# A change to a kernel

A Trainium2 kernel in raw Bass. Each change is traced through the code before it is run; then its result is given, and at the end why.

## The inputs

From the reference program:

~~~python
D_MODEL = 1024
BATCH = 1
SEQ = 512
DEPTH = 2
HEAD_DIM = 64
ROT_DIM = HEAD_DIM // 4
ROPE_THETA = 500000.0
A_GROUPS = ((128, 1), (512, 4), (2048, 16))
A_HEADS = 8
B_HEADS = D_MODEL // (2 * HEAD_DIM)
D_FF = ((8 * D_MODEL // 3 + 255) // 256) * 256
CONV_WIDTH = 3
Q_BLOCK = 128
N_A_LAYERS = DEPTH // 2
N_B_LAYERS = DEPTH - N_A_LAYERS
NORM_EPS = 1e-6
SUBLN_EPS = 1e-5
NEG_INF = -1e30
kernel_name = "yoco_dilated_diffattn_convffn_block"
~~~

The reference program's inputs, by name, type and shape:

~~~text
x: float32 [1, 512, 1024]
c: float32 [1, 1024]
positions: int32 [1, 512]
mod_mix_w: float32 [2, 1024, 3072]
mod_mix_b: float32 [2, 3072]
mod_ffn_w: float32 [2, 1024, 3072]
mod_ffn_b: float32 [2, 3072]
norm_pre_mix: float32 [2, 1024]
norm_post_mix: float32 [2, 1024]
norm_pre_ffn: float32 [2, 1024]
norm_post_ffn: float32 [2, 1024]
ffn_w_gate: float32 [2, 1024, 2816]
ffn_w_up: float32 [2, 1024, 2816]
ffn_conv_w: float32 [2, 3, 2816]
ffn_conv_b: float32 [2, 2816]
ffn_w_down: float32 [2, 2816, 1024]
a_w_qkv: float32 [1, 1024, 4608]
a_w_o: float32 [1, 512, 1024]
kv_norm: float32 [1024]
kv_mod_w: float32 [1024, 2048]
kv_mod_b: float32 [2048]
b_w_k: float32 [1024, 1024]
b_w_v: float32 [1024, 1024]
b_w_q: float32 [1, 1024, 1024]
b_lambda_q1: float32 [1, 64]
b_lambda_k1: float32 [1, 64]
b_lambda_q2: float32 [1, 64]
b_lambda_k2: float32 [1, 64]
b_subln: float32 [1, 128]
b_w_o: float32 [1, 1024, 1024]
~~~

## The kernel

This version passes the check below. Parts that the changes do not touch are left out, as marked.

~~~python
import math
from contextlib import ExitStack
import numpy as np
import concourse.bass as bass
from concourse import mybir
F32 = mybir.dt.float32
F32R = mybir.dt.float32r
BF16 = mybir.dt.bfloat16
I32 = mybir.dt.int32
ALU = mybir.AluOpType
ACT = mybir.ActivationFunctionType
AX = mybir.AxisListType
P = 128
# ... lines 14 to 27 left out
        self.stream, self.k, self.step, self.before = stream, k, step, before
class Count:
    def __init__(self, eng):
        self.eng, self.n, self.turn, self.per = eng, {}, None, {}
    def _number(self, sig, ahead, more):
# ... lines 33 to 38 left out
        return sig.sems[event % sig.k], (self.turn * (per // sig.k * sig.step) + value if per else value)
    def done(self, sig, ahead=0):
        return self._number(sig, ahead, 1)
    def here(self, sig, ahead=0):
        event = self.n.get(sig.stream, 0) + ahead
        return sig.sems[event % sig.k], sig.step
# ... lines 45 to 47 left out
    def passed(self, stream, events=1):
        self.n[stream] = self.n.get(stream, 0) + events
# ... lines 50 to 71 left out
def yoco_trunk(nc, x, c, positions, mod_mix_w, mod_mix_b, mod_ffn_w, mod_ffn_b,
# ... lines 73 to 76 left out
    _, T, D = x.shape
    FF = ffn_w_gate.shape[2]
    DT = D // P
    FT = FF // P
    NT = T // P
    A_INNER = a_w_o.shape[1]
    PAIRS = A_INNER // P
# ... lines 84 to 90 left out
    MIX, FFN, KV = (0, 3 * DT), (6 * DT, 9 * DT), 12 * DT
# ... lines 92 to 94 left out
    CONV = 4 * FT
    with ExitStack() as ctx:
        def sb(name, shape, dt=F32, where=ctx):
            return where.enter_context(nc.sbuf_tensor(name, shape, dt))
        x_tok = sb("x_tok", [P, NT, D])
# ... lines 100 to 112 left out
        cosT = sb("cosT", [P, T])
        sinT = sb("sinT", [P, T])
# ... lines 115 to 121 left out
        small = sb("small", [P, 32])
# ... lines 123 to 133 left out
        FREQ, RMASK, RKEEP, RSIGN, SUBLN, NEGLAM, SUBG = range(7)
# ... lines 135 to 157 left out
        with ExitStack() as start_mem:
# ... lines 159 to 165 left out
            lams = sb("lams", [1, 8], F32, start_mem)
# ... lines 167 to 181 left out
        rdiag = macc[:, NT:2 * NT, :]
# ... lines 183 to 197 left out
        ps = pb("ps", [P, 8, T])
# ... lines 199 to 221 left out
        t_free = signal("t_free", "tjob", 2)
# ... lines 223 to 264 left out
        full_front = signal("full_front", "norm")
        full_back = signal("full_back", "norm")
# ... lines 267 to 289 left out
        lam_summed = signal("lam_summed", "lam_summed")
        lam_exped = signal("lam_exped", "lam_exped")
        lam_ready = signal("lam_ready", "lam_ready")
        angles_ready = signal("angles_ready", "angles_ready")
        sines_ready = signal("sines_ready", "sines_ready")
        tables_ready = signal("tables_ready", "tables_ready")
# ... lines 296 to 304 left out
        KINDS = [(g, w) for g in range(3) for w in (1, 0)]
        VECS, TABLES, ROWS = 6, 7, 6
# ... lines 307 to 313 stand in the diff
            first = P if n == 1 else 0
            return slice(first, first + (n + 1) * P)
# ... lines 316 to 324 left out
        def tile_cols(j):
            return slice(j * P, (j + 1) * P)
# ... lines 327 to 335 left out
        def _(sp):
            at = Count(sp)
            def load(src, cols=P):
                sp.wait_ge(*at.done(lo_ready, -3))
                k = src.shape[1]
                dst = raw[:, at.at("chunk", 3), 0:k * cols].rearrange("p (k n) -> p k n", n=cols)
                sp.dma_start(dst, src).then_inc(*at.here(w_landed))
# ... lines 343 to 350 left out
            sp.dma_start(x_tok[:], x[0].rearrange("(t p) d -> p t d", p=P)).then_inc(*at.here(x_landed))
            def load_values(g, n):
                sp.wait_ge(*at.done(lo_ready, -3))
                first, cols = (g * 3 + 2) * A_INNER, value_cols(g)
# ... lines 355 to 358 left out
            def load_last_values(c):
                sp.wait_ge(*at.done(lo_ready, -3))
                for g in (1, 2):
                    first = (g * 3 + 2) * A_INNER + (PAIRS - 1) * P
                    src = a_w_qkv[0][4 * c * P:(4 * c + 4) * P, first:first + P].rearrange("(k p) n -> p k n", p=P)
                    dst = raw[:, at.at("chunk", 3), :].rearrange("p (k g n) -> p k g n", k=4, g=2)[:, :, g - 1, :]
                    if g == 1:
                        sp.dma_start(dst, src).then_inc(*at.here(v_landed))
                    else:
                        sp.dma_start(dst, src).then_inc(*at.here(w_landed))
                at.passed("chunk")
                at.passed("vchunk")
            for half in range(2):
                for j in range(4 * half, 4 * half + 4):
                    col, k0 = half * 4 * P + (D if j % 4 > 1 else 0), j % 2 * (D // 2)
                    sp.dma_start(mstart[:, j], mod_mix_w[0][k0:k0 + D // 2, col:col + 4 * P].rearrange("(k p) n -> p k n", p=P)).then_inc(mods_landed[j].sems[0], 16)
# ... lines 375 to 415 left out
            for t in range(NT):
                sp.wait_ge(*at.done(x_new))
                sp.dma_start(out[0][t * P:(t + 1) * P, :], x_tok[:, t, :]).then_inc(*at.here(stored))
# ... lines 419 to 422 left out
        def _(pe):
# ... lines 424 to 449 left out
            def job():
                pe.wait_ge(*at.done(t_free, -2))
# ... lines 452 to 481 left out
            def enter(sources, order):
                norms = len(set(order))
                banks, slots = [], []
                for b in range(3):
                    pe.wait_ge(*at.done(acc_free, b - 3))
                    banks.append(acc[(at.n.get("bank", 0) + b) % 3])
                    slots.append((at.n.get("chunk", 0) + b) % 3)
                def half(b, h, k0=0, k1=DT):
                    cols = slice(2 * P * h, 2 * P * h + 2 * P)
                    hi, lo = sources[b]
                    for k in range(k0, k1):
                        mm = product(banks[b][:, cols], (slots[b], slice(k * P, (k + 1) * P)), hi(k)[:, cols], lo(k)[:, cols],
                                     k == 0, k == DT - 1)
                    return mm
                for h in range(2):
                    seen = -1
                    for n, b in enumerate((0, 2, 1) if norms > 1 else (0, 1, 2)):
                        if order[b] > seen:
                            seen = order[b]
                            pe.wait_ge(*at.done(n_ready, norms * h + seen))
                        if h == 0:
                            pe.wait_ge(*at.done(lo_ready, b))
                        last = norms > 1 and b == 2 and h == 1
                        mm = half(b, h, 0, DT - 1 if last else DT)
                        if h == 0 and n == 0:
                            turn_x(2)
                            turn_x(3)
                        if h == 1 and not last:
                            mm.then_inc(*at.here(chunk_used, b))
                if norms > 1:
                    half(2, 1, DT - 1, DT).then_inc(*at.here(chunk_used, 2))
                at.passed("norm", 2 * norms)
                at.passed("tok", NT)
# ... lines 515 to 526 stand in the diff
                def operands(k, b=0):
                    if gated:
                        pe.wait_ge(*at.done(g_ready, k))
                    pe.wait_ge(*at.done(lo_ready, b))
                def spreads():
                    if turn_last is not None:
# ... lines 533 to 535 left out
                    pe.wait_ge(*at.done(t_free, -2))
                    pe.wait_ge(*at.done(t_free, -1))
# ... lines 538 to 552 left out
                for t in range(NT):
                    for b in range(3):
# ... lines 555 to 557 left out
                        if t == NT - 1:
                            mm.then_inc(*at.here(chunk_used, b))
                            if b == 1 and norms:
                                turn_x(0)
# ... lines 562 to 565 left out
                if norms:
                    turn_x(1)
# ... lines 568 to 573 left out
            def turn_rows(n, r):
                bank = job()
                job_done(pe.transpose(bank[:, 0:n], rows[0:n, r, :], identf[0:n, 0:n]))
            turn_rows(NVEC, 0)
            pe.wait_ge(*at.done(table_landed, TABLES - 1))
            turn_rows(NMOD, 1)
            pe.wait_ge(*at.done(rope_rows))
            pe.wait_ge(*at.done(row_landed, ROWS - 1))
            bank = job()
# ... lines 583 to 590 stand in the diff
                job_done(pe.matmul(bank[:, 0:1], onesf[0:1, :], lams[0:1, 4:5], start=True, stop=True))
            def shift_columns(j):
                bank = job()
                pe.wait_ge(*at.done(mods_landed[j]))
                for n in range(4):
                    for k in range(DT // 2):
                        ins = pe.matmul(bank[:, n:n + 1], mstart[:, j, k, tile_cols(n)], csil[:, k:k + 1],
# ... lines 598 to 602 left out
            def values_chunk(g, c, between=None):
                pe.wait_ge(*at.done(lo_ready))
                slot = at.at("chunk", 3)
                if g == 0 and c in (0, 2):
                    for k in (2 * c, 2 * c + 1):
                        pe.wait_ge(*at.done(h_ready, k))
                        w = slice(k % 2 * value_cols(g), (k % 2 + 1) * value_cols(g))
                        for t in range(NT):
                            for n, (a, b) in enumerate(((hhi, whi), (hhi, wlo), (hlo, whi))):
                                mm = pe.matmul(ps[:, t, 0:value_cols(g)], a[:, k, tile_cols(t)], b[:, slot, w], start=(k == 0 and n == 0), stop=False)
                    mm.then_inc(*at.here(chunk_used))
                    at.passed("chunk")
                    return
                if g == 0:
                    pe.wait_ge(*at.done(h_ready, 2 * c + 1))
                for t in range(NT):
                    if t == 2 and between is not None:
                        between()
                    if g and c == 0:
                        pe.wait_ge(*at.done(v_out, t - NT))
                        if g == 1 and t < 2:
                            pe.wait_ge(*at.done(pair_free, t - 2))
                    for k in (2 * c, 2 * c + 1):
                        w = slice(k % 2 * value_cols(g), (k % 2 + 1) * value_cols(g))
                        for n, (a, b) in enumerate(((hhi, whi), (hhi, wlo), (hlo, whi))):
                            mm = pe.matmul(ps[:, t, 0:value_cols(g)], a[:, k, tile_cols(t)], b[:, slot, w], start=(k == 0 and n == 0), stop=(k == DT - 1 and n == 2))
                    if c == DT // 2 - 1 and t < NT - 1:
                        mm.then_inc(*at.here(v_ready))
                        at.passed("vtok")
                mm.then_inc(*at.here(chunk_used))
                at.passed("chunk")
                if c == DT // 2 - 1:
                    at.passed("vout", NT)
            def pair_columns(first, n):
                at.passed("mod", 2 * n)
                pe.wait_ge(*at.done(m_summed, -1))
                columns_of([macc[:, 2 * ((first + j) % 4) + half, :] for j in range(n) for half in range(2)])
            pe.wait_ge(*at.done(x_scaled, 1))
            pe.wait_ge(*at.done(x_scaled_too, 1))
            for k in range(DT):
                if k >= 4:
                    pe.wait_ge(*at.done(z_out, k - 4))
                for t in range(NT):
                    ins = pe.transpose(ps[:, START_BANKS[k % 4], tile_cols(t)], xn0[:, t, tile_cols(k)], identf[:])
                ins.then_inc(*at.here(xn_turned, k))
            start_sums(0)
            keep_warm(WARM_SUMS, ps[:, 2, :])
            values_chunk(0, 0)
# ... lines 651 to 656 stand in the diff
            at.passed("h", DT)
            def part(half):
                h = tiles(hhi, hlo)
# ... lines 660 to 676 left out
            def attend_pair(proj, pair):
                def group_scores(hh, g, cls, passes):
                    r = slice(hh * HEAD_DIM, (hh + 1) * HEAD_DIM)
                    for n in passes:
                        q, k = ((qhi, khi0), (qhi, klo0), (qlo, khi0))[n]
                        keys = slice(0, T) if g == 0 else tile_cols(cls)
                        out_ = pair_scores[:, 2 * hh, :] if g == 0 else pair_scores[:, 1, tile_cols(2 * hh + g - 1)]
                        mm = pe.matmul(out_, q[r, g, tile_cols(cls)], k[r, g, keys], start=(n == 0 and (g == 0 or (g, hh) == (1, 1))),
# ... lines 685 to 702 left out
                def values(p, hh, back):
                    pe.wait_ge(*at.done(t_free, back))
                    pe.wait_ge(*at.done(t_free, back + 1))
# ... lines 706 to 820 left out
            def output_of_a():
# ... lines 822 to 829 left out
                pe.wait_ge(*at.done(t_free, -2))
                products(early, 0)
                products(early, 1)
                pe.wait_ge(*at.done(t_free, -1))
# ... lines 834 to 872 left out
            def values_b(g, c, ts):
                slot = at.at("chunk", 3) if g or c == 3 else (at.n["chunk"] + c) % 3
                for t in ts:
                    if g and c == 0:
                        pe.wait_ge(*at.done(v_out, t - NT))
                    for k in (2 * c, 2 * c + 1):
                        w = slice(k % 2 * T, k % 2 * T + T)
                        for n, (a, b) in enumerate(((khi, whi), (khi, wlo), (klo, whi))):
                            mm = pe.matmul(ps[:, V_BANKS[t], :], a[:, k, tile_cols(t)], b[:, slot, w], start=(k == 0 and n == 0), stop=(k == DT - 1 and n == 2))
# ... lines 882 to 898 left out
            def enter_b():
                pe.wait_ge(*at.done(n_ready, 0))
# ... lines 901 to 909 stand in the diff
                at.passed("chunk", 3)
                pe.wait_ge(*at.done(lo_ready))
# ... lines 912 to 930 left out
                for b in (-1, -2):
                    pe.wait_ge(*at.done(t_free, b))
                pe.wait_ge(*at.done(v_out, -1))
                at.passed("norm", 4)
                at.passed("tok", NT)
                at.passed("tokx", NT)
            def scores_b(head, group):
# ... lines 938 to 942 left out
                banks = score_banks(head, group)
# ... lines 944 to 966 left out
            def values_of(head, group, jobs=1):
# ... lines 968 to 970 left out
                for j, n in enumerate(GROUPS[group]):
                    first = unit_cols(n).start // P
# ... lines 973 to 1060 left out
        def _(act):
# ... lines 1062 to 1074 left out
            def job_ready():
                act.wait_ge(*at.done(t_ready))
                return turned[at.at("tjob", 2)]
            def job_read(ins):
                ins.then_inc(*at.here(t_free))
                at.passed("tjob")
# ... lines 1081 to 1085 left out
            def token_stage(kt, buffers, norms, diags=False, split_ahead=0):
                full = buffers[1]
# ... lines 1088 to 1094 left out
                def split_next():
                    if norms:
                        at.passed("chunk")
                        split_head()
                        split[0] += 1
# ... lines 1100 to 1105 left out
                def square_x(t):
# ... lines 1107 to 1109 left out
                    act.activation(junk(1), x_tok[:, t, :], ACT.Square, scale=D ** -0.5,
                                   accum_out=X_SUM[:, t:t + 1]).then_inc(*at.here(x_summed, t))
                def fronts(pair, norm, ahead=0):
                    pre, shift = norm[1:]
                    act.wait_ge(*at.done(x_turned, 2 * pair + 1))
# ... lines 1115 to 1121 stand in the diff
                    hi, slot = norm[0], at.n.get("norm", 0) % 2
                    for half, made in enumerate((full_front, full_back)):
                        act.wait_ge(*at.done(made))
                        ks = slice(half * DT // 2, (half + 1) * DT // 2)
                        act.activation(hi[:, ks, pair * 2 * P:(pair + 1) * 2 * P], full[:, slot, ks, :], ACT.Copy).then_inc(*at.here(n_hi))
                        at.passed("nhi")
                    at.passed("norm")
                if not norms:
                    for t in range(NT):
                        square_y(t)
                else:
                    square_y(0)
                    square_x(0)
                    square_y(1)
                    square_y(2)
                    square_x(1)
# ... lines 1138 to 1154 stand in the diff
                at.passed("ydone", NT - 1)
            act.dma_start(rows[C_ROW:C_ROW + DT, 0, :], c_rows).then_inc(*at.here(vec_landed))
            for dst, src in ((PRE_MIX, norm_pre_mix), (POST_MIX, norm_post_mix), (PRE_FFN, norm_pre_ffn), (POST_FFN, norm_post_ffn)):
                act.dma_start(rows[dst:dst + 2 * DT, 0, :], src.rearrange("l (r n) -> (l r) n", n=P)).then_inc(*at.here(vec_landed))
            act.dma_start(rows[KVN:KVN + DT, 0, :], kv_norm.rearrange("(r n) -> r n", n=P)).then_inc(*at.here(vec_landed))
            for j, v in enumerate((b_lambda_q1, b_lambda_q2, b_lambda_k1, b_lambda_k2)):
# ... lines 1161 to 1169 left out
            act.wait_ge(*at.done(t_free))
            act.activation(EXPC, vcol[:, C_ROW:C_ROW + DT], ACT.Exp, scale=-1.0).then_inc(*at.here(c_exped))
            at.passed("tjob", 2)
            act.wait_ge(*at.done(x_landed))
            for t in range(NT):
                act.activation(junk(0), x_tok[:, t, :], ACT.Square, scale=D ** -0.5,
# ... lines 1176 to 1183 stand in the diff
                at.passed("x_scaled")
            for k in range(DT):
                if k == 4:
                    split_head(0)
# ... lines 1188 to 1193 stand in the diff
                if whole:
                    act.wait_ge(*at.done(h_ready, k - 3))
                    act.activation(tmp[:, k % 3, :], z0[:, k, :], ACT.Identity, scale=gain, bias=shift)
                act.activation(hhi[:, k, :], z0[:, k, :], ACT.Identity, scale=gain, bias=shift).then_inc(*at.here(h_hi, k))
            def values_chunk(g, c):
                if c == DT // 2 - 1:
                    for t in range(NT):
                        act.wait_ge(*at.done(v_ready if t < NT - 1 else chunk_used))
                        act.activation(vA[:, g, t, 0:value_cols(g)], ps[:, t, 0:value_cols(g)], ACT.Copy).then_inc(*at.here(v_out))
                        if t < NT - 1:
                            at.passed("vtok")
                        at.passed("vout")
                at.passed("chunk")
                split_head()
# ... lines 1208 to 1210 left out
            h_head(2, True)
            h_head(3, True)
            split_head(2)
# ... lines 1214 to 1226 stand in the diff
                ins = act.activation(masks[:, start:start + 2 * P], near[:], ACT.Copy)
                if cls < CLASSES:
                    act.activation(masks[:, start + 2 * P:start + 6 * P], score_mask0(cls), ACT.Copy)
            ins.then_inc(*at.here(masks_laid))
            def read_head_of_o(dst, natural, scale=None):
                bank = job_ready()
                src = classed(bank[:]) if natural is not None else bank[:]
                func = dict(func=ACT.Copy) if scale is None else dict(func=ACT.Copy, scale=scale)
                act.activation(dst, src, **func).then_inc(*at.here(s_chain))
# ... lines 1236 to 1406 left out
            def head_of(kind, head):
                dst = (qk_odd if head % 2 else qk_even)[2 if kind else 0]
                act.wait_ge(*at.done(roped))
                at.passed("rope")
                act.activation(dst[:], qkB1[:, kind, :], ACT.Copy, **(dict() if kind else dict(scale=SCORE_SCALE))).then_inc(*at.here(qk_hi))
# ... lines 1412 to 1426 left out
            def out_b(head, group):
                act.wait_ge(*at.done(b_pv, 3 * head + group))
                for j, n in enumerate(GROUPS[group]):
                    act.activation(oraw[:, n, :], ps[:, 6, tile_cols(j)], ACT.Copy, scale=rden[:, n, 0:1]).then_inc(*at.here(b_out, 4 * head + n))
# ... lines 1431 to 1437 left out
            def head_of_out(head):
                act.wait_ge(*at.done(b_turned))
                act.activation(ohi1[:, head, :], ps[:, 5, :], ACT.Copy, scale=small[:, SUBG:SUBG + 1]).then_inc(*at.here(s_chain))
# ... lines 1441 to 1501 left out
        def _(dve):
            at = Count(dve)
            def chain(ins):
                ins.then_inc(*at.here(v_chain))
                dve.wait_ge(*at.done(v_chain))
                at.passed("vchain")
            def split_rest(ahead=2):
                slot = (at.n.get("chunk", 0) + ahead) % 3
                dve.wait_ge(*at.done(hi_ready, ahead))
                head = whi[:, slot, :].bitcast(F32)
                dve.tensor_tensor(wlo[:, slot, :], raw[:, slot, :], head, ALU.subtract).then_inc(*at.here(lo_ready, ahead))
            def job_ready():
                dve.wait_ge(*at.done(t_ready))
                return turned[at.at("tjob", 2)]
            def job_read(ins):
                ins.then_inc(*at.here(t_free))
                at.passed("tjob")
            def gain_diagonal(set_, half, diag):
                gains = postg[:, set_ * DT + 4 * half:set_ * DT + 4 * half + 4]
                dve.tensor_tensor(diag.rearrange("p (a b) -> p a b", a=4),
                                  identf[:].rearrange("p (a b) -> p a b", a=1).to_broadcast([P, 4, P]),
                                  gains.rearrange("p (a b) -> p a b", b=1).to_broadcast([P, 4, P]),
                                  ALU.mult).then_inc(*at.here(diag_ready))
# ... lines 1525 to 1530 left out
            def token_stage(kt, buffers, norms, late=None, split_ahead=0):
                u, full = buffers
                for k in range(split_ahead, kt - 3):
                    at.passed("chunk")
                    split_rest()
                    if late is not None:
                        late(k)
                split = [0]
                def split_next():
                    if norms:
                        at.passed("chunk")
                        split_rest()
                        split[0] += 1
                def gained(t):
# ... lines 1545 to 1547 left out
                    dve.tensor_tensor(u[:, t % 2, :], token_bank(t).rearrange("p a n -> p (a n)"), gb[:], ALU.mult).then_inc(*at.here(u_ready, t))
                def added(t):
                    dve.wait_ge(*at.done(u_ready, t))
                    dve.wait_ge(*at.done(y_rms, t))
                    dve.scalar_tensor_tensor(x_tok[:, t, :], u[:, t % 2, :], Y_RMS[:, t:t + 1], x_tok[:, t, :],
                                             ALU.mult, ALU.add).then_inc(*at.here(x_new, t))
                def backs(pair, norm, ahead=0):
                    pre, shift = norm[2:]
                    dve.wait_ge(*at.done(x_turned, 2 * pair + 1))
# ... lines 1557 to 1563 stand in the diff
                def rests(pair, norm):
                    hi, lo = norm[:2]
                    slot = at.n.get("norm", 0) % 2
                    for half in range(2):
                        dve.wait_ge(*at.done(n_hi))
                        at.passed("nhi")
                        if half:
                            dve.wait_ge(*at.done(full_back))
                        ks, cols = slice(half * DT // 2, (half + 1) * DT // 2), slice(pair * 2 * P, (pair + 1) * 2 * P)
                        ins = dve.tensor_tensor(lo[:, ks, cols], full[:, slot, ks, :], hi[:, ks, cols].bitcast(F32), ALU.subtract)
                    ins.then_inc(*at.here(n_ready))
                    at.passed("norm")
                dve.wait_ge(*at.done(t_free, -2))
                dve.wait_ge(*at.done(t_free, -1))
                if not norms:
                    for t in range(NT):
                        gained(t)
                        added(t)
                else:
                    gained(0)
                    added(0)
                    gained(1)
                    added(1)
                    gained(2)
# ... lines 1588 to 1603 stand in the diff
                at.passed("ydone", NT - 1)
            def mod_columns(col, n):
                bank = job_ready()
                job_read(dve.tensor_tensor(modc[:, bass.ds(col, n)], bank[:, 0:n], bcol[:, bass.ds(col, n)], ALU.add))
            def mod_half(sums, pair, half):
# ... lines 1609 to 1611 left out
                for k in range(DT // 2):
                    src, factor = mraw[:, slot, k, :], csil[:, half * DT // 2 + k:half * DT // 2 + k + 1]
                    if half == 0 and k == 0:
                        ins = dve.tensor_scalar(sum_, src, factor, None, ALU.mult)
                    else:
                        if k == 0:
                            dve.wait_ge(*at.done(m_summed, -1))
                        ins = dve.scalar_tensor_tensor(sum_, src, factor, sum_, ALU.mult, ALU.add)
# ... lines 1620 to 1623 left out
            def pre_scale(set_, col, gain):
                chain(dve.scalar_tensor_tensor(presc[:, set_ * DT:(set_ + 1) * DT], modc[:, col + DT:col + 2 * DT], 1.0,
                                               vcol[:, gain:gain + DT], ALU.add, ALU.mult))
            def post_gain(set_, col, gain):
                chain(dve.tensor_tensor(postg[:, set_ * DT:(set_ + 1) * DT], modc[:, col + 2 * DT:col + 3 * DT],
                                        vcol[:, gain:gain + DT], ALU.mult))
            dve.wait_ge(*at.done(consts_ready))
            for col, sig in enumerate((exped, o_out, g_ready, m_summed, m_summed)):
                dve.memset(marks[:, col:col + 1], 0.0).then_inc(*at.here(sig))
# ... lines 1633 to 1643 left out
            def read_columns(dst, n):
                bank = job_ready()
                job_read(dve.tensor_copy(dst, bank[:, 0:n]))
            read_columns(vcol[:], NVEC)
            dve.wait_ge(*at.done(c_exped))
            chain(dve.tensor_scalar(EXPC, EXPC, 1.0, None, ALU.add))
            chain(dve.reciprocal(EXPC, EXPC))
            dve.tensor_tensor(csil[:], vcol[:, C_ROW:C_ROW + DT], EXPC, ALU.mult).then_inc(*at.here(c_ready))
            dve.wait_ge(*at.done(c_ready))
            def lambda_sums():
                dve.wait_ge(*at.done(row_landed, ROWS - 1))
                chain(dve.tensor_tensor(lamr[0:1, 0:2, :], lamr[0:1, 0:2, :], lamr[0:1, 2:4, :], ALU.mult))
                dve.tensor_reduce(lams[0:1, 0:2], lamr[0:1, 0:2, :], AX.X, ALU.add).then_inc(*at.here(lam_summed))
            def lambda_value():
                dve.wait_ge(*at.done(lam_exped))
                chain(dve.tensor_tensor(lams[0:1, 5:6], lams[0:1, 3:4], lams[0:1, 2:3], ALU.subtract))
                dve.tensor_scalar(lams[0:1, 4:5], lams[0:1, 5:6], -LAM_INIT, None, ALU.add).then_inc(*at.here(lam_ready))
            def scale_last_tokens():
                dve.wait_ge(*at.done(x_scale))
# ... lines 1663 to 1669 stand in the diff
                    src, row = mstart[:, j, k, :], j % 2 * (DT // 2) + k
                    if first and k == 0:
                        ins = dve.tensor_scalar(sum_, src, csil[:, row:row + 1], None, ALU.mult)
                    else:
# ... lines 1674 to 1679 stand in the diff
                bank = job_ready()
                col = MIX[0] + 4
                job_read(dve.tensor_tensor(modc[:, col:col + 4], bank[:, 0:4], bcol[:, col:col + 4], ALU.add))
            def sums_read(half):
                bank = job_ready()
                if not half:
                    bank = ps[:, 3, :]
                col, gain = MIX[0] + 4 * half, MIX[0] + DT + 4 * half
                if half:
                    dve.wait_ge(*at.done(t_free, -1))
                dve.tensor_tensor(modc[:, col:col + 4], (modc if half else bcol)[:, col:col + 4], bank[:, 0:4], ALU.add)
                job_read(dve.tensor_tensor(modc[:, gain:gain + 4], bank[:, 4:8], bcol[:, gain:gain + 4], ALU.add))
                dve.wait_ge(*at.done(t_free, -1))
                dve.scalar_tensor_tensor(presc[:, 4 * half:4 * half + 4], modc[:, gain:gain + 4], 1.0,
                                         vcol[:, PRE_MIX + 4 * half:PRE_MIX + 4 * half + 4], ALU.add, ALU.mult).then_inc(*at.here(m_known, half))
            def h_rest(k, whole):
                if not whole:
                    gain, shift = presc[:, k:k + 1], modc[:, MIX[0] + k:MIX[0] + k + 1]
                    dve.wait_ge(*at.done(m_known, k // 4))
                    if k >= 3:
                        dve.wait_ge(*at.done(h_ready, k - 3))
                    chain(dve.tensor_scalar(tmp[:, k % 3, :], z0[:, k, :], gain, shift, ALU.mult, ALU.add))
# ... lines 1702 to 1719 stand in the diff
            part2 = math.floor((two_pi - part1) * 2 ** 20) / 2 ** 20
            part3 = two_pi - part1 - part2
            rounder = 1.5 * 2 ** 23
            limit = 3.1415925
            chain(dve.tensor_copy(k0, posi[:]))
            chain(dve.tensor_scalar(a0, k0, small[:, FREQ:FREQ + 1], None, ALU.mult))
            chain(dve.tensor_scalar(k0, a0, 1.0 / two_pi, rounder, ALU.mult, ALU.add))
# ... lines 1727 to 1746 stand in the diff
            dve.tensor_scalar(ang[:, 0:2, :], ang[:, 0:2, :], limit, -limit, ALU.min, ALU.max).then_inc(*at.here(angles_ready))
            dve.wait_ge(*at.done(diffs_ready))
# ... lines 1749 to 1761 stand in the diff
            dve.wait_ge(*at.done(tables_ready))
            partner = [(i + ROT_HALF) % (2 * ROT_HALF) if i < 2 * ROT_HALF else i for i in range(32)]
            def rope(dst, bank, free, ahead=0):
                part, whole = tmp[:, 0, :], tmp[:, 1, :]
                dve.wait_ge(*at.done(chunk_used, ahead))
                dve.wait_ge(*at.done(roped, -1))
                dve.tensor_tensor(whole, bank, cosT[:], ALU.mult)
                dve.stream_shuffle(part, bank, partner).then_inc(*at.here(free))
                dve.wait_ge(*at.done(free))
                chain(dve.tensor_tensor(part, part, sinT[:], ALU.mult))
                dve.tensor_tensor(dst, part, whole, ALU.add).then_inc(*at.here(roped))
                at.passed("rope")
            def rest_of_qk(s):
                g, kind = KINDS[s]
                dve.wait_ge(*at.done(qk_heads))
                if kind:
                    ins = dve.tensor_tensor(klo0[:, g, :], qkB[:, 2 * g + 1, :], khi0[:, g, :].bitcast(F32), ALU.subtract)
                else:
                    ins = dve.scalar_tensor_tensor(qlo[:, g, :], qkB[:, 2 * g, :], SCORE_SCALE, qhi[:, g, :].bitcast(F32),
                                                   ALU.mult, ALU.subtract)
# ... lines 1782 to 1789 left out
            def pair_columns(first, n):
                mod_columns(mod_column(first), 2 * n)
# ... lines 1792 to 1795 left out
            def rest_of_chunk():
                at.passed("chunk")
                split_rest()
            def values_chunk(step):
                rest_of_chunk()
                mod_halves(V_HALVES[step])
                if step in (7, 10):
                    pair_columns(0 if step == 7 else 2, 2)
            for step in range(1, 4):
                values_chunk(step)
            def first_pair():
                for s in range(6):
                    g, kind = KINDS[s]
                    rope_chunk(s)
                    rest_of_chunk()
                    rest_of_qk(s)
                dve.wait_ge(*at.done(masks_laid))
            def attend_pair(proj, pair):
                def maxima(p):
                    dve.wait_ge(*at.done(ps_ready, p))
                    for hh in range(2):
                        dve.tensor_tensor_reduce(head_prob(p, hh, proj), head_scores(hh), head_mask(p, hh), -1.0, 3e38,
                                                 ALU.add, ALU.min, nmax[:, hh, p % 2:p % 2 + 1]).then_inc(*at.here(maxed, 2 * p + hh))
# ... lines 1819 to 1861 left out
                else:
# ... lines 1863 to 1880 left out
                    dve.wait_ge(*at.done(t_free, -1))
# ... lines 1882 to 1904 left out
            def ffn(layer, pairs, start, gain):
                def tap(t, ft):
                    col = layer * CONV + t * FT + ft
                    return convc[:, col:col + 1]
                def feature_tile(ft):
                    bank = acc[at.at("bank", 3)]
                    dve.wait_ge(*at.done(tap_ready))
                    for t, shift in ((1, 1), (0, 2)):
                        conv = tmp[:, 0, shift:T]
                        ins = dve.scalar_tensor_tensor(conv, bank[:, 0:T - shift], tap(t, ft), conv, ALU.mult, ALU.add)
# ... lines 1915 to 1929 left out
                    dve.tensor_tensor(tmp[:, 2, :], bank, tmp[:, 1, :], ALU.mult).then_inc(*at.here(acc_free))
# ... lines 1931 to 1938 left out
                    if ft == SPREADS[0] - 1:
                        if layer:
                            dve.wait_ge(*at.done(t_free, -1))
# ... lines 1942 to 1955 left out
            dve.wait_ge(*at.done(t_free, -1))
# ... lines 1957 to 1960 left out
            def rest_of(kind, head):
                qh, ql, kh, kl = qk_odd if head % 2 else qk_even
                dve.wait_ge(*at.done(qk_hi))
                if kind:
                    ins = dve.tensor_tensor(kl[:], qkB1[:, 1, :], kh[:].bitcast(F32), ALU.subtract)
                else:
                    ins = dve.scalar_tensor_tensor(ql[:], qkB1[:, 0, :], SCORE_SCALE, qh[:].bitcast(F32), ALU.mult, ALU.subtract)
# ... lines 1968 to 1981 left out
            def join_b(head, n):
# ... lines 1983 to 1989 left out
                dve.scalar_tensor_tensor(one, two, mixf[:], one, ALU.mult, ALU.add).then_inc(*at.here(joined, 4 * head + n))
            def rest_of_out(head):
                dve.wait_ge(*at.done(s_chain))
                at.passed("schain")
                dve.scalar_tensor_tensor(olo1[:, head, :], ps[:, 5, :], small[:, SUBG:SUBG + 1], ohi1[:, head, :].bitcast(F32),
                                         ALU.mult, ALU.subtract).then_inc(*at.here(b_read))
# ... lines 1996 to 2042 left out
            dve.wait_ge(*at.done(t_free, -1))
# ... lines 2044 to 2048 left out
        def _(pool):
            at = Count(pool)
            def chain(ins):
                ins.then_inc(*at.here(g_chain))
                pool.wait_ge(*at.done(g_chain))
                at.passed("gchain")
# ... lines 2055 to 2071 left out
            def rms(dst, sums, at_):
                dst, sums = dst[:, at_], sums[:, at_]
# ... lines 2074 to 2079 left out
            def token_stage(norms):
# ... lines 2081 to 2083 left out
                def of_x(t):
                    pool.wait_ge(*at.done(x_summed, t))
                    chain(rms(X_RMS, X_SUM, slice(t, t + 1)))
                    pool.tensor_scalar(rdiag[:, t, :], identf[:], X_RMS[:, t:t + 1], None, ALU.mult).then_inc(*at.here(x_rms, t))
# ... lines 2088 to 2107 left out
            def ffn(layer):
                def fetch_pair(pair):
                    w, first = ((mod_ffn_w[1], -DT) if layer else (mod_mix_w[1], 0) if pair < 12 else
# ... lines 2111 to 2154 left out
~~~

## The check

Each version is built for the chip and then run in the instruction-level simulator with its race detector on. The run must end, and the outputs must be finite and agree with the reference within bounds. A version can fail by a data race, a semaphore race, a deadlock, NaN or inf, wrong values, a read of memory that it has not written, or a refusal by the build. The simulator fills memory that was never written with NaN and refuses most reads of bytes that still belong to an earlier tile. The race detector takes semaphore waits and drains, with what follows from them, as order. Queue order serves between TensorE's matmuls and transposes, except in the row-tile case below; on another engine it does not order a compute instruction's write after an earlier compute instruction's read, whatever the distance. It also counts as data races, when nothing orders them, two engines on one PSUM bank and 32-partition quadrant, reads included; two matmuls from different row tiles of one tiling mode into one bank and quadrant; and two Pool instructions in which different Q7 cores both read or both write the same 16 partitions, the cores being counted from each operand's start partition. A wait on an engine's compute instruction covers its earlier compute instructions. Most reads of SBUF or PSUM bytes last written under another tensor's name are refused, padding included.

## Change 1, to the kernel above

~~~diff
--- before.py
+++ after.py
@@ -307,7 +307,9 @@
         V_HALVES = (0, 0, 1, 1, 1, 1, 2, 2, 1, 1, 2, 0)
         GROUPS = ((0, 1), (2,), (3,))
         START_BANKS = (4, 7, 0, 1)
-        V_BANKS = (2, 3, 4, 7)
+        V_BANKS = (4, 7, 2, 3)
+        def turned_banks(pair, norms):
+            return (0, 1, 5, 6) if pair and norms == 2 else range(4 * pair, 4 * pair + 4)
         def score_banks(head, group):
             return (2, 3) if (head + group) % 2 == 0 else (4, 7)
         def unit_cols(n):
@@ -515,12 +517,13 @@
                 at.passed("tokx", NT)
                 at.passed("chunk", 3)
                 at.passed("bank", 3)
-            def turn_x(t):
+            def turn_x(t, norms=1):
+                banks = turned_banks(t // 2, norms)
                 pe.wait_ge(*at.done(u_ready, t | 1))
                 pe.wait_ge(*at.done(x_rms, t))
                 for k in range(DT):
                     col = (k % 2) * 2 * P + (t % 2) * P
-                    ins = pe.matmul(ps[:, t // 2 * 4 + k // 2, col:col + P], x_tok[:, t, tile_cols(k)], rdiag[:, t, :],
+                    ins = pe.matmul(ps[:, banks[k // 2], col:col + P], x_tok[:, t, tile_cols(k)], rdiag[:, t, :],
                                     start=True, stop=True)
                 ins.then_inc(*at.here(x_turned, t))
             def token_stage(hi, lo, kt, diags=None, gated=False, norms=True, turn_last=None, lead=1):
@@ -583,8 +586,6 @@
             for j in range(5):
                 ins = pe.matmul(bank[:, j:j + 1], row1[0:1, j, :], onesf[0:1, 0:1], start=True, stop=True)
             job_done(ins)
-            for r in (2, 3):
-                turn_rows(CONV, r)
             def lambda_column():
                 pe.wait_ge(*at.done(lam_ready))
                 bank = job()
@@ -651,6 +652,8 @@
             lambda_column()
             shift_columns(4)
             values_chunk(0, 1, lambda: start_sums(1))
+            for r in (2, 3):
+                turn_rows(CONV, r)
             keep_warm(WARM_START, ps[:, 4, :])
             values_chunk(0, 2)
             values_chunk(0, 3)
@@ -901,9 +904,11 @@
                 for c in range(3):
                     pe.wait_ge(*at.done(lo_ready, c))
                     values_b(0, c, (0, 1))
-                    if c == 0:
-                        turn_x(2)
-                        turn_x(3)
+                    if c == 1:
+                        pe.wait_ge(*at.done(full_front, 1))
+                        pe.wait_ge(*at.done(full_back, 1))
+                        turn_x(2, 2)
+                        turn_x(3, 2)
                 pe.wait_ge(*at.done(n_ready, 2))
                 for c in range(3):
                     values_b(0, c, (2, 3)).then_inc(*at.here(chunk_used, c))
@@ -1115,7 +1120,7 @@
                     act.wait_ge(*at.done(n_ready, ahead - 2))
                     slot = (at.n.get("norm", 0) + ahead) % 2
                     for k in range(DT // 2):
-                        ins = act.activation(full[:, slot, k, :], ps[:, 4 * pair + k // 2, k % 2 * 2 * P:k % 2 * 2 * P + 2 * P], ACT.Identity,
+                        ins = act.activation(full[:, slot, k, :], ps[:, turned_banks(pair, len(norms))[k // 2], k % 2 * 2 * P:k % 2 * 2 * P + 2 * P], ACT.Identity,
                                              scale=presc[:, pre * DT + k:pre * DT + k + 1], bias=modc[:, shift + k:shift + k + 1])
                     ins.then_inc(*at.here(full_front, ahead))
                 def heads(pair, norm):
@@ -1138,17 +1143,19 @@
                     split_next()
                     square_y(3)
                     square_x(2)
-                    for n, norm in enumerate(norms):
-                        fronts(0, norm, n)
+                    fronts(0, norms[0])
                     heads(0, norms[0])
+                    if len(norms) > 1:
+                        split_next()
+                        fronts(0, norms[1])
                     square_x(3)
-                    for norm in norms[1:]:
-                        heads(0, norm)
                     split_next()
-                    split_next()
-                    for n, norm in enumerate(norms):
-                        fronts(1, norm, n)
+                    if len(norms) > 1:
+                        heads(0, norms[1])
+                    else:
+                        split_next()
                     for norm in norms:
+                        fronts(1, norm)
                         heads(1, norm)
                     at.passed("tokx", NT)
                 at.passed("tok", NT)
@@ -1176,8 +1183,6 @@
                                accum_out=X_SUM[:, t:t + 1]).then_inc(*at.here(x_squared))
                 act.wait_ge(*at.done(x_squared))
                 at.passed("x_squared")
-            act.wait_ge(*at.done(lam_summed))
-            act.activation(lams[0:1, 2:4], lams[0:1, 0:2], ACT.Exp).then_inc(*at.here(lam_exped))
             act.wait_ge(*at.done(x_scale))
             for t in range(2):
                 act.activation(xn0[:, t, :], x_tok[:, t, :], ACT.Copy, scale=X_RMS[:, t:t + 1]).then_inc(*at.here(x_scaled))
@@ -1188,6 +1193,8 @@
                 act.wait_ge(*at.done(xn_turned, k))
                 act.activation(classed(z0[:, k, :]), by_class(ps[:, START_BANKS[k % 4], :]), ACT.Copy).then_inc(*at.here(z_out, k))
             at.passed("tjob", 7)
+            act.wait_ge(*at.done(lam_summed))
+            act.activation(lams[0:1, 2:4], lams[0:1, 0:2], ACT.Exp).then_inc(*at.here(lam_exped))
             def h_head(k, whole):
                 gain, shift = presc[:, k:k + 1], modc[:, MIX[0] + k:MIX[0] + k + 1]
                 act.wait_ge(*at.done(m_known, k // 4))
@@ -1214,13 +1221,13 @@
             values_chunk(0, 0)
             for k in range(4, DT):
                 h_head(k, False)
+            for c in range(1, DT // 2):
+                values_chunk(0, c)
+            at.passed("h", DT)
             act.wait_ge(*at.done(angles_ready))
             for dst, j in ((sinT, 0), (cosT, 1)):
                 act.activation(classed(dst[:]), by_class(ang[:, j, :]), ACT.Sin).then_inc(*at.here(sines_ready))
                 at.passed("sines_ready")
-            for c in range(1, DT // 2):
-                values_chunk(0, c)
-            at.passed("h", DT)
             act.wait_ge(*at.done(masks_ready))
             for cls in range(CLASSES + 1):
                 start = cls * 6 * P
@@ -1557,7 +1564,7 @@
                     dve.wait_ge(*at.done(n_ready, ahead - 2))
                     slot = (at.n.get("norm", 0) + ahead) % 2
                     for k in range(DT // 2, DT):
-                        ins = dve.tensor_scalar(full[:, slot, k, :], ps[:, 4 * pair + k // 2, k % 2 * 2 * P:k % 2 * 2 * P + 2 * P],
+                        ins = dve.tensor_scalar(full[:, slot, k, :], ps[:, turned_banks(pair, len(norms))[k // 2], k % 2 * 2 * P:k % 2 * 2 * P + 2 * P],
                                                 presc[:, pre * DT + k:pre * DT + k + 1], modc[:, shift + k:shift + k + 1],
                                                 ALU.mult, ALU.add)
                     ins.then_inc(*at.here(full_back, ahead))
@@ -1588,16 +1595,21 @@
                     added(2)
                     split_next()
                     gained(3)
-                    for n, norm in enumerate(norms):
-                        backs(0, norm, n)
-                    added(3)
+                    backs(0, norms[0])
+                    if len(norms) > 1:
+                        rests(0, norms[0])
+                        added(3)
+                        split_next()
+                        backs(0, norms[1])
+                        split_next()
+                        rests(0, norms[1])
+                    else:
+                        added(3)
+                        rests(0, norms[0])
+                        split_next()
+                        split_next()
                     for norm in norms:
-                        rests(0, norm)
-                    split_next()
-                    split_next()
-                    for n, norm in enumerate(norms):
-                        backs(1, norm, n)
-                    for norm in norms:
+                        backs(1, norm)
                         rests(1, norm)
                     at.passed("tokx", NT)
                 at.passed("tok", NT)
@@ -1663,7 +1675,7 @@
                 for t in (2, 3):
                     dve.tensor_scalar(xn0[:, t, :], x_tok[:, t, :], X_RMS[:, t:t + 1], None, ALU.mult).then_inc(*at.here(x_scaled_too))
                     at.passed("x_scaled_too")
-            def start_tile(j, dst, first, number=None):
+            def start_tile(j, dst, first, number=None, after_two=None):
                 sum_ = macc0[:, dst:dst + 4, :].rearrange("p a n -> p (a n)")
                 dve.wait_ge(*at.done(mods_landed[j]))
                 for k in range(DT // 2):
@@ -1674,6 +1686,8 @@
                         ins = dve.scalar_tensor_tensor(sum_, src, csil[:, row:row + 1], sum_, ALU.mult, ALU.add)
                     if number is None or k < DT // 2 - 1:
                         chain(ins)
+                    if k == 1 and after_two is not None:
+                        after_two()
                 if number is not None:
                     ins.then_inc(*at.here(m0_summed, number))
             def shift_read():
@@ -1702,18 +1716,38 @@
                 dve.wait_ge(*at.done(h_hi, k))
                 dve.tensor_tensor(hlo[:, k, :], tmp[:, k % 3, :], hhi[:, k, :].bitcast(F32), ALU.subtract).then_inc(*at.here(h_ready, k))
             start_tile(0, 0, True)
+            start_tile(1, 0, False, 0, scale_last_tokens)
+            start_tile(2, 4, True)
+            start_tile(3, 4, False, 1)
             lambda_sums()
             read_columns(bcol[:], NMOD)
             read_columns(small[:, 0:5], 5)
-            start_tile(1, 0, False, 0)
             dve.wait_ge(*at.done(t_free, -1))
             chain(dve.tensor_scalar(small[:, SUBG:SUBG + 1], small[:, SUBLN:SUBLN + 1], 1.0 - LAM_INIT, None, ALU.mult))
+            split_rest(0)
+            dve.wait_ge(*at.done(t_free, -2))
+            sums_read(0)
+            h_rest(0, False)
+            h_rest(1, True)
+            split_rest(1)
+            start_tile(5, 0, True, 2)
+            lambda_value()
+            h_rest(2, True)
+            h_rest(3, True)
+            start_tile(6, 4, True)
+            start_tile(7, 4, False, 3)
+            split_rest(2)
+            bank = job_ready()
+            job_read(dve.tensor_copy(small[:, NEGLAM:NEGLAM + 1], bank[:, 0:1]))
+            shift_read()
+            sums_read(1)
+            for k in range(4, DT):
+                h_rest(k, False)
+            at.passed("chunk")
+            split_rest()
+            at.passed("h", DT)
             read_columns(convc[:, 0:CONV], CONV)
             read_columns(convc[:, CONV:2 * CONV], CONV)
-            scale_last_tokens()
-            lambda_value()
-            start_tile(2, 4, True)
-            start_tile(3, 4, False, 1)
             a0, a1, k0 = ang[:, 0, :], ang[:, 1, :], ang[:, 2, :]
             two_pi = 2.0 * math.pi
             part1 = 6.28125
@@ -1727,20 +1761,8 @@
             chain(dve.tensor_scalar(k0, k0, -rounder, None, ALU.add))
             for part in (part1, part2, part3):
                 chain(dve.scalar_tensor_tensor(a0, k0, -part, a0, ALU.mult, ALU.add))
-            split_rest(0)
-            dve.wait_ge(*at.done(t_free, -4))
-            sums_read(0)
-            h_rest(0, False)
-            h_rest(1, True)
-            split_rest(1)
-            start_tile(5, 0, True, 2)
-            bank = job_ready()
-            job_read(dve.tensor_copy(small[:, NEGLAM:NEGLAM + 1], bank[:, 0:1]))
-            h_rest(2, True)
-            h_rest(3, True)
-            start_tile(6, 4, True)
-            start_tile(7, 4, False, 3)
-            split_rest(2)
+            at.passed("chunk")
+            split_rest()
             chain(dve.tensor_scalar(a1, a0, math.pi / 2, None, ALU.add))
             chain(dve.tensor_scalar(k0, a1, limit, -two_pi, ALU.is_gt, ALU.mult))
             chain(dve.tensor_tensor(a1, a1, k0, ALU.add))
@@ -1749,13 +1771,6 @@
             diffs = tmp[:, 3, 0:P].bitcast(I32)
             chain(dve.tensor_single_scalar(diffs, diffs, 3, ALU.bitwise_and))
             dve.tensor_scalar(near[:, P:2 * P], diffs, 0.0, MASKED, ALU.is_gt, ALU.mult).then_inc(*at.here(near_ready))
-            shift_read()
-            sums_read(1)
-            for k in range(4, DT):
-                h_rest(k, False)
-            at.passed("chunk")
-            split_rest()
-            at.passed("h", DT)
             dve.wait_ge(*at.done(sines_ready, 1))
             chain(dve.tensor_scalar(sinT[:], sinT[:], small[:, RSIGN:RSIGN + 1], None, ALU.mult))
             dve.tensor_scalar(cosT[:], cosT[:], small[:, RMASK:RMASK + 1], small[:, RKEEP:RKEEP + 1], ALU.mult, ALU.add).then_inc(*at.here(tables_ready))
~~~

### Trace

1. Diff, hunk by hunk:
   - 307: `V_BANKS` becomes (4,7,2,3). `turned_banks` gives pair 1 banks (0,1,5,6) with two norms, else 4..7.
   - 515: `turn_x` takes `norms` and picks its banks from it.
   - 583/651: the `turn_rows(CONV, r)` jobs move behind `values_chunk(0, 1)`.
   - 901: in `enter_b`, `turn_x(2, 2)` and `turn_x(3, 2)` move to c == 1, behind `full_front` and `full_back` event 1.
   - 1115/1557: `fronts` and `backs` read through `turned_banks`.
   - 1138/1588: the two-norm order on ScalarE and VectorE (`norm`, `chunk` streams).
   - 1176/1188: the lambda Exp moves behind the z0 copies.
   - 1214: the Sin activations move behind the group-0 values.
   - 1663/1674: `start_tile` gains the hook `after_two`.
   - 1702 to 1749: the VectorE start is reordered (`tjob`, `chunk`, `lo_ready`, `t_free`).

2. `tjob` order. TensorE now issues NVEC 0, NMOD 1, row1 2, start sums 3, lambda 4, shift 5, sums(1) 6, conv 7 and 8, reading `start_sums` as one job each (its body is left out). VectorE reads vcol, bcol, small, `sums_read(0)`, NEGLAM, `shift_read`, `sums_read(1)`, convc, convc. The orders agree. Parities of jobs 3 to 6 (1,0,1,0) equal those of old jobs 5 to 8. ScalarE's `at.passed("tjob", 2)` plus 7 is still 9.

3. `dve.wait_ge(*at.done(t_free, -2))` before `sums_read(0)`: tjob is 3, so event 1, the bcol read. The old -4 from 5 was also event 1. The wait `t_free, -1` before SUBG is event 2, the small read. Both cover their bytes.

4. Can conv job 8 lock TensorE? It waits `t_free` event 6, from `sums_read(1)`, which needs `start_sums(1)`, issued inside the earlier `values_chunk(0, 1)`. `split_rest(2)` needs `hi_ready` 2 from ScalarE's `split_head(2)`, after `h_head(3)`. No cycle.

5. Lambda: the Exp follows the z0 loop, which needs `xn_turned`, hence xn0 tokens 2 and 3. `scale_last_tokens` runs as `after_two` in `start_tile(1, ...)`, before any wait on lambda. `lambda_sums` is ahead of `lambda_value` on VectorE. This closes.

6. Two-norm token stage. ScalarE: fronts(0,n0), heads, split, fronts(0,n1), square_x(3), split, heads. VectorE: backs(0,n0), rests, added(3), split, backs(0,n1), split, rests. square_x(3) needs added(3), which needs only `n_hi` of heads(0,n0), already issued. Three `split_next` on each side, as before. One norm also gives three, in the old order.

7. PSUM in `enter_b`. Assuming each token bank spans two banks in order, tokens 2 and 3 occupy banks 4 to 7. Values t 0 and 1 write 4 and 7 after `n_ready` 0. VectorE sends that after gained(3), and after `n_hi`, which ScalarE sends after square_y(3). Covered. `turn_x(2, 2)` overwrites banks 0 and 1, last read by fronts event 1; `full_front, 1` closes it. Values t 2 and 3 go to banks 2 and 3, last read by backs event 1; `full_back, 1` closes it. Whether the hidden rest of `enter_b` writes bank 0 or 1 before norm event 3 is read cannot be seen.

8. Does `enter` with two norms now mismatch, since it calls `turn_x(2)` with norms=1? `enter_b` passes four norm events for the two-norm stage, so `enter` appears to serve single-norm stages. No finding.

9. `chunk` stream at the start, old code. VectorE: `split_rest(0)`, (1), (2) give events 0, 1, 2. One `at.passed("chunk")`; `split_rest()` gives event 0+1+2 = 3. Then `for step in range(1, 4): values_chunk(step)` gives 4, 5, 6, and n ends at 4. ScalarE: heads 0, 1, 2, then `values_chunk(0, 0)` gives 3, and c = 1, 2, 3 give 4, 5, 6, n = 4. TensorE passes four chunks in group 0. All agree at 4.

10. New code on VectorE. After the h_rest loop: passed, `split_rest()`, event 3. After the three-part reduction of a0: passed, `split_rest()` again, event 4. Only one such pair is removed, in hunk 1749. The printed loop `range(1, 4)` is outside the diff and runs all three steps: events 5, 6, 7, and n ends at 5. Does another line take a chunk away? `rest_of_chunk` is still passed plus split, and no hunk touches it or the loop. ScalarE's changed hunk keeps `values_chunk(0, 0)` and `range(1, DT // 2)`, n = 4. VectorE is one ahead from here on.

11. The extra split itself: event 4 waits `hi_ready` 4, sent by ScalarE in `values_chunk(0, 1)`, now ahead of `act.wait_ge(*at.done(angles_ready))`. It proceeds. `sines_ready` needs ScalarE through `values_chunk(0, 3)`, which needs `lo_ready` 3, already sent. Steps 1 and 2 take events 5 and 6, both already headed.

12. Step 3 waits `hi_ready` event 7. ScalarE reaches that head only in the first pair's chunk work, and whi slot 7 % 3 = 1 still holds chunk 4 until TensorE has used it. If ScalarE makes the q/k head of s = 0 before that split, it needs `roped`, which VectorE issues only after step 3: a cycle at once. Those ScalarE lines are left out.

13. If the split comes first there, VectorE continues with numbers one too high. In `rope`, `dve.wait_ge(*at.done(chunk_used, ahead))` waits for one chunk more than the bank needs, and every `split_rest` waits for a head one later than its partner makes. The old sequence paired every VectorE split with one ScalarE head. With one VectorE split more and no head more, the last split waits for an `hi_ready` that nobody sends. Every path ends in a wait that cannot be met.

14. Could a race come first? The shifted waits are later, not earlier, and `lo_ready` is sent only after the true `hi_ready` and subtraction, so `sp.wait_ge(*at.done(lo_ready, -3))` still protects raw. Excess waiting orders more, not less. The Trainium skill's "Debugging Trainium Hangs" names an unsatisfiable set of semaphore waits as a usual cause of a hang; this is one.

15. Weighing: job numbering, start order and the `enter_b` banks close on the printed lines. The duplicated `at.passed("chunk")` / `split_rest()` with the step loop unchanged is certain on every schedule. The hidden part of `enter_b` is only a possible race, and later. The forecast is a hang, most likely around VectorE's third values step or the first pair.

Verdict before the run: it deadlocks (chance of passing: 5 in 100).

### Result

The version deadlocked.

~~~text
DeadlockException: Deadlock detected!
simulate(): machine quiescent with 41 timeline(s) still parked — deadlock:
  core 0 I-10368: parked on SemWait { wait: SyncWait { sync_type: semaphore, id: 105, ant_name: Some("chunk_used"), wait_mode: sem_ge_imm, wait_value: Some(11), wait_reg: None }, receive_overhead_ns: 11 }
  core 0 I-13130: parked on SemWait { wait: SyncWait { sync_type: semaphore, id: 114, ant_name: Some("m_summed"), wait_mode: sem_ge_imm, wait_value: Some(5), wait_reg: None }, receive_overhead_ns: 8 }
  core 0 I-8182: parked on SemWait { wait: SyncWait { sync_type: semaphore, id: 130, ant_name: Some("roped"), wait_mode: sem_ge_imm, wait_value: Some(6), wait_reg: None }, receive_overhead_ns: 8 }
  core 0 I-872: parked on SemWait { wait: SyncWait { sync_type: semaphore, id: 132, ant_name: Some("pair_free1"), wait_mode: sem_ge_imm, wait_value: Some(3), wait_reg: None }, receive_overhead_ns: 29 }
[cut]
~~~

## Trying a fix

Steps 10 and 13 found it: the second pair in VectorE's start duplicates step 1 of `range(1, 4)`. `chunk_used` 11 is event 10, which matches `rope` at s = 5 with `chunk` one high; it should ask 10. The wait for `roped` 6 matches the missing rope event 5. The message is cut.

~~~diff
--- before.py
+++ after.py
@@ -1817,5 +1817,5 @@
                 if step in (7, 10):
                     pair_columns(0 if step == 7 else 2, 2)
-            for step in range(1, 4):
+            for step in range(2, 4):
                 values_chunk(step)
             def first_pair():
~~~

The start makes splits 3 and 4, and steps 2 and 3 make 5 and 6, so `chunk` ends at 4 on VectorE as on ScalarE and TensorE. Step 1 carried no other work if `mod_halves(0)` is empty, as `V_HALVES[1]` being 0 suggests. The early split stays among the angle lines. The remaining risk is a fault that the hang hid: the left-out part of `enter_b` may write banks 0, 1, 5 or 6 before the second pair's readers finish. Chance of passing: 72 in 100.

The patched version passed the check.

The run confirms that one trip too many was the only fault that the check met, and that the left-out rest of `enter_b` raises none; the patched version was not run on a chip. The patch cures the fault and gives up nothing of the change. Dropping the second hoisted pair would also restore the count, but would lose the early split. That `mod_halves(0)` is empty remains a guess at left-out lines.

## Why change 1 failed

An engine's `Count` numbers its waits by what that engine itself has passed, so VectorE has to pass one chunk for each that TensorE and ScalarE pass. Before the change, one hoisted pair and the three trips of the values loop made the four chunks of group 0. With two hoisted pairs the loop may make only two trips. The count was right on every engine before, so each `rope` waited for the matmuls of its own chunk. With one chunk too many, the sixth `rope` asks for the use of chunk 10 in place of chunk 9, and that use never comes. The line that keeps TensorE from finishing chunk 10 until this rope is done is the `pair_free` wait in `values_chunk`, at which the stop shows it parked (`pair_free1` 3).

A chip would hang too: the code's semaphore arithmetic is unmeetable, and the Trainium skill's "Debugging Trainium Hangs" lists an unsatisfiable set of waits as a cause.

The trace in hindsight. The forecast of a hang was right. Step 10 decided it: "n ends at 5" against 4 recounts correctly. Step 13 is false in where the run stops: "the last split waits for an `hi_ready` that nobody sends". The sixth rope's wait comes first, although the same step had named that rope wait as one chunk late. Step 12's conditional cycle before the first rope did not occur, as the printed `roped` wait implies five ropes done; it rested on left-out ScalarE lines. Step 6 says too much with "needs only `n_hi`": `added(3)` also waits for `u_ready` and `y_rms`, which do not depend on `square_x(3)` in the printed lines, so its order still closes. Step 2 assumed one job per `start_sums`, step 7 the token banks, and step 8 guessed which stages `enter` serves; the patched version keeps all the lines concerned and passes, so the check finds no fault there.

To carry over. When a producer step is hoisted ahead of a loop that also performs it, recount that stream's events on every engine up to the next shared wait, and confirm that each engine's total still agrees with its partners', here by the loop giving up one trip for the one that was hoisted.
